# A change to a kernel

A Trainium2 kernel in Tile. Each change is traced through the code before it is run; then its result is given, and at the end why.

## The inputs

From the reference program:

~~~python
D_MODEL = 1024
BATCH = 1
SEQ = 512
DEPTH = 2
GRID_W = 64
CTX_LEN = 256
HEAD_DIM = 64
N_HEADS = D_MODEL // HEAD_DIM
HEADS_A = N_HEADS // 2
HEADS_B = N_HEADS - HEADS_A
GQA_GROUP = 4
KV_A = HEADS_A // GQA_GROUP
KV_B = HEADS_B // GQA_GROUP
WINDOW = 128
Q_BLOCK = 128
HEADS_C = D_MODEL // (2 * HEAD_DIM)
FFN_HIDDEN = ((8 * D_MODEL // 3 + 255) // 256) * 256
ROPE_THETA = 10000.0
EPS = 1e-6
NEG_INF = -1e30
N_EVEN = (DEPTH + 1) // 2
N_ODD = DEPTH // 2
EVEN_IN = (HEADS_A + 2 * KV_A + HEADS_B + 2 * KV_B) * HEAD_DIM
EVEN_OUT = (HEADS_A + HEADS_B) * HEAD_DIM
ODD_IN = 3 * 2 * HEADS_C * HEAD_DIM
ODD_OUT = HEADS_C * 2 * HEAD_DIM
kernel_name = "hybrid_dit_window_axial_diff_prefix"
_drawn_inputs = setup_inputs
def setup_inputs(seed: int = 0) -> dict:
    key = jax.random.key(seed)
    ks = jax.random.split(key, 26)
    f32 = jnp.float32
    def nrm(k, shape, s):
        return jax.random.normal(k, shape, f32) * s
    def gain(k, shape):
        return 1.0 + 0.02 * jax.random.normal(k, shape, f32)
    D, F, d = D_MODEL, FFN_HIDDEN, HEAD_DIM
    return {
        "x": nrm(ks[0], (BATCH, SEQ, D), 1.0),
        "c": nrm(ks[1], (BATCH, D), 1.0),
        "ctx": nrm(ks[2], (BATCH, CTX_LEN, D), 1.0),
        "c_ctx": nrm(ks[3], (D,), 1.0),
        "mod_w": nrm(ks[4], (DEPTH, D, 6 * D), 0.5 * D ** -0.5),
        "mod_b": nrm(ks[5], (DEPTH, 6 * D), 0.02),
        "norm_mix_w": gain(ks[6], (DEPTH, D)),
        "norm_ffn_w": gain(ks[7], (DEPTH, D)),
        "ev_w_in": nrm(ks[8], (N_EVEN, D, EVEN_IN), D ** -0.5),
        "ev_w_out": nrm(ks[9], (N_EVEN, EVEN_OUT, D), EVEN_OUT ** -0.5),
        "ev_qn_a": gain(ks[10], (N_EVEN, d)),
        "ev_kn_a": gain(ks[11], (N_EVEN, d)),
        "ev_qn_b": gain(ks[12], (N_EVEN, d)),
        "ev_kn_b": gain(ks[13], (N_EVEN, d)),
        "ev_sink_a": nrm(ks[14], (N_EVEN, HEADS_A), 0.5),
        "od_w_in": nrm(ks[15], (N_ODD, D, ODD_IN), D ** -0.5),
        "od_w_out": nrm(ks[16], (N_ODD, ODD_OUT, D), ODD_OUT ** -0.5),
        "od_qn": gain(ks[17], (N_ODD, d)),
        "od_kn": gain(ks[18], (N_ODD, d)),
        "od_lq1": nrm(ks[19], (N_ODD, d), 0.1),
        "od_lk1": nrm(ks[20], (N_ODD, d), 0.1),
        "od_lq2": nrm(ks[21], (N_ODD, d), 0.1),
        "od_lk2": nrm(ks[22], (N_ODD, d), 0.1),
        "od_subln": gain(ks[23], (N_ODD, 2 * d)),
        "ffn_w_in": nrm(ks[24], (DEPTH, D, 2 * F), D ** -0.5),
        "ffn_w_out": nrm(ks[25], (DEPTH, F, D), F ** -0.5),
    }
def setup_inputs(seed=0):
    import zlib
    import numpy as np
    out = dict(_drawn_inputs(seed))
    spreads = {}
    factors = {'norm_mix_w': 8.0,
     'norm_ffn_w': 6.625,
     'ev_qn_a': 8.0,
     'ev_kn_a': 8.0,
     'ev_qn_b': 8.0,
     'ev_kn_b': 8.0,
     'ev_sink_a': 8.0,
     'od_qn': 8.0,
     'od_kn': 8.0,
     'od_lq1': 8.0,
     'od_lk1': 8.0,
     'od_lq2': 37.516,
     'od_lk2': 8.0,
     'od_subln': 197.35}
    for name, (base, spread) in spreads.items():
        noise = np.random.default_rng([zlib.crc32(name.encode()), seed]).standard_normal(out[name].shape)
        drawn = base * np.exp(spread * noise) if base else spread * noise
        out[name] = __import__('jax').numpy.asarray(drawn.astype(out[name].dtype))
    for name, factor in factors.items():
        out[name] = (out[name] * factor).astype(out[name].dtype)
    return out
~~~

## The kernel

This version passes the check below. Parts that the changes do not touch are left out, as marked.

~~~python
import math
from contextlib import ExitStack, contextmanager
import numpy as np
import concourse.bass as bass
import concourse.tile as tile
from concourse import mybir
from concourse._compat import with_exitstack
F32 = mybir.dt.float32
F32R = mybir.dt.float32r
BF16 = mybir.dt.bfloat16
AF = mybir.ActivationFunctionType
ALU = mybir.AluOpType
AX = mybir.AxisListType
AP = bass.AP
P = 128
D = 1024
KT = D // P
SEQ = 512
CTX = 256
NT = (SEQ + CTX) // P
NTX = SEQ // P
TOK = SEQ + CTX
HD = 64
FFN = 2816
NF = FFN // P
EPS = 1e-6
NEG = -1e30
GRID_W = 64
THETA = 10000.0
CTX_FIRST = (4, 5, 0, 1, 2, 3)
WBUF = 5
PBUF = 4
MODS0 = (0, 2, 2, 0)
LAM_INIT = 0.8 - 0.6 * math.exp(-0.3)
C_ID, C_S2, C_ONE, C_S4 = 0, 128, 130, 258
C_N = C_S4 + 4
def swap_pairs(ap):
    dims = [list(d) for d in ap.ap]
    step, n = dims[-1]
    return AP(ap.tensor, ap.offset + step, dims[:-1] + [[2 * step, n // 2], [-step, 2]])
def bc(ap, pos, n):
    dims = [list(d) for d in ap.ap]
    return AP(ap.tensor, ap.offset, dims[:pos] + [[0, n]] + dims[pos:])
def dram_rows(ap, n=P):
    return AP(ap.tensor, ap.offset, [[0, n]] + [list(d) for d in ap.ap])
@with_exitstack
def backbone(es: ExitStack, tc: tile.TileContext, x, c, ctx, c_ctx, mod_w, mod_b, norm_mix_w, norm_ffn_w,
# ... lines 48 to 51 left out
    PSUM = bass.MemoryType.PSUM
    cp = es.enter_context(tc.tile_pool(name="cp", bufs=1))
    keep = es.enter_context(tc.tile_pool(name="keep", bufs=1))
    small = es.enter_context(tc.tile_pool(name="small", bufs=6))
    dram = es.enter_context(tc.tile_pool(name="dram", bufs=1, space=bass.MemoryType.DRAM))
    p_1 = es.enter_context(tc.tile_pool(name="p_1", bufs=1, space=PSUM))
    p_sc = None
    turn = {"acc": 0, "tr": 0, "sum": 0}
    def phase_pool(name, side="left", **kw):
        return tc.tile_pool(name=name, bufs=1, side=side, reuse_waits="tile", **kw)
    class Pool:
        def __init__(self, name, side="left", **kw):
            self.cm = phase_pool(name, side, **kw)
            self.pool = self.cm.__enter__()
        def close(self):
            self.cm.__exit__(None, None, None)
    def raw_tile(shape, name):
        return keep.tile(shape, F32, name=name, tag="raw", bufs=2)
    def acc_tile(name, n=512, one=None):
        if one is None:
            one = turn["acc"] = 1 - turn["acc"]
        return p_1.tile([P, 512], F32, name=name, tag=f"acc{one}")[:, :n]
    def z_tile(name, shape):
        return acc_tile(name).rearrange("p (k c) -> p k c", c=P)
    def tr_tile(name, shape, dt=F32, one=None):
        if one is None:
            one = turn["tr"] = 1 - turn["tr"]
        return p_1.tile(shape, dt, name=name, tag=f"tr{one}")
    @contextmanager
    def behind(*names):
        with ExitStack() as st:
            for name in names:
                if name in turn:
                    st.enter_context(tc.issue_after(turn[name].ins))
            yield
    def f32(ap):
        return ap.bitcast(F32)
    cst = cp.tile([P, C_N], F32, name="cst")
    nc.sync.dma_start(cst, consts)
    start = Pool("start")
    rows = start.pool.tile([48, P], F32, name="rows")
# ... lines 93 to 96 left out
    brows = start.pool.tile([96, P], F32, name="brows")
    nc.scalar.dma_start(brows, mod_b.rearrange("l (k p) -> (l k) p", p=P))
    ident = cst[:, C_ID:C_ID + P]
    identr = cp.tile([P, P], F32R, name="identr")
    nc.scalar.copy(identr, ident)
    identb = cp.tile([P, P], BF16, name="identb")
    nc.scalar.copy(identb, ident)
    maskb = cp.tile([P, 2, P], BF16, name="maskb")
    mk = start.pool.tile([P, 2, P], F32, name="mk")
    nc.scalar.dma_start(mk, masks)
    nc.scalar.copy(maskb, mk)
    neghalf = cp.tile([P, 8], F32, name="neghalf")
# ... lines 109 to 112 left out
    cols = cp.tile([P, 48], F32, name="cols")
# ... lines 114 to 116 left out
    bcol = cp.tile([P, 2, 6, KT], F32, name="bcol")
    nc.vector.tensor_copy(bcol.rearrange("p l j k -> p (l j k)"), pb)
    s_pad = cp.tile([P, KT, 32], F32, name="s_pad")
# ... lines 120 to 122 left out
    def rsqrt(ss, n, inv, tag):
        r = small.tile([P, n], F32, name="rs_" + tag, tag="rs_" + tag)
        nc.gpsimd.tensor_scalar(r, ss, inv, EPS, ALU.mult, ALU.add)
        nc.gpsimd.tensor_tensor(r, r, neghalf[:, :n], ALU.pow)
        return r
    modc = [cp.tile([P, 6, KT, 2], F32, name=f"modc{l}") for l in range(2)]
    aff = [cp.tile([P, 2, KT, 2], F32, name=f"aff{l}") for l in range(2)]
    def mod_chunk(l, part, n, new_tile, pool, bank, wide=None, room=("modr", 1)):
        width, pieces = 256, 2
        c0 = part * D + n * width
        ps = p_1.tile([P, width], F32, name="mod", tag=bank) if wide is None else \
            wide.pool.tile([P, 1024], F32, name="mod", tag="sc", bufs=2)[:, :width]
        kp = KT // pieces
        for pc in range(pieces):
            w = new_tile([P, kp, width], "modw")
            nc.sync.dma_start(
                w, mod_w[l, pc * kp * P:(pc + 1) * kp * P, c0:c0 + width].rearrange("(j p) n -> p j n", p=P))
            for a in range(kp):
                k = pc * kp + a
                j = k % 4
                nc.tensor.matmul(ps[32 * j:32 * j + 32, :], s_pad[:, k, :], w[:, a, :],
                                 start=k < 4, stop=k >= 4, tile_position=(0, 32 * j))
        r = pool.tile([P, width], F32, name="modr", tag=room[0], bufs=room[1])
        nc.scalar.copy(r, ps)
        nb = width // P
        k0, k1 = n * nb, (n + 1) * nb
        pc2 = p_1.tile([P, nb, 2], F32, name="modcol", tag=bank)
        for b in range(nb):
            nc.tensor.matmul(pc2[:, b, :], r[:, b * P:(b + 1) * P], sel2, start=True, stop=True)
        add_mod(l, part, k0, k1, pc2, 2)
    def mods_by_pool(chunks, pool, bank=None):
        width = 256
        def bank_tile(name, shape):
            return tr_tile(name, shape) if bank is None else p_1.tile(shape, F32, name=name, tag=bank)
        all_accs = []
        for l, part, n, streams in chunks:
            c0 = part * D + n * width
            accs = [pool.tile([P, width], F32, name="ma", tag="ma", bufs=4) for _ in range(streams)]
            for pc in range(2):
                w = pool.tile([P, 4, width], F32, name="modw", tag="mw", bufs=2)
                nc.sync.dma_start(
                    w, mod_w[l, pc * 4 * P:(pc + 1) * 4 * P, c0:c0 + width].rearrange("(j p) n -> p j n", p=P))
                for i, acc in reversed(list(enumerate(accs))):
                    pr = pool.tile([P, 4, width], F32, name="modp", tag="mp", bufs=1) if i else w
                    for k in range(4):
                        kk = 8 * i + 4 * pc + k
                        nc.scalar.activation(pr[:, k], w[:, k], AF.Copy, scale=cols[:, kk:kk + 1])
                    nc.gpsimd.tensor_add(pr[:, 0:2], pr[:, 0:2], pr[:, 2:4])
                    if pc == 0:
                        nc.gpsimd.tensor_add(acc, pr[:, 0], pr[:, 1])
                    else:
                        nc.gpsimd.tensor_add(pr[:, 0], pr[:, 0], pr[:, 1])
                        nc.gpsimd.tensor_add(acc, acc, pr[:, 0])
            all_accs.extend(accs)
        def finish():
            ps = bank_tile("modrow", [P, width])
            for j, acc in enumerate(all_accs):
                nc.tensor.matmul(ps[32 * j:32 * j + 32, :], cst[:, C_ONE:C_ONE + 32], acc, start=True, stop=True,
                                 tile_position=(0, 32 * j))
            m = len(all_accs)
            r = all_accs[0]
            nc.scalar.copy(r[:32 * m], ps[:32 * m])
            ps = bank_tile("modcol", [P, 2, m])
            for b in range(2):
                nc.tensor.matmul(ps[:, b, :], r[:32 * m, b * P:(b + 1) * P], cst[:32 * m, C_S4:C_S4 + m],
                                 start=True, stop=True)
            i = 0
            for l, part, n, streams in chunks:
                add_mod(l, part, 2 * n, 2 * n + 2, ps[:, :, i:i + streams], streams)
                i += streams
        return finish
    def add_mod(l, part, k0, k1, ps, streams):
        mc = modc[l][:, part, k0:k1, 0:streams]
        nc.vector.tensor_tensor(mc, ps, bc(bcol[:, l, part, k0:k1], 2, streams), ALU.add)
        if part in (1, 4):
            f = 0 if part == 1 else 1
            w0 = 16 + 16 * f + 8 * l
            nc.vector.scalar_tensor_tensor(aff[l][:, f, k0:k1, 0:streams], mc, 1.0,
                                           bc(cols[:, w0 + k0:w0 + k1], 2, streams), ALU.add, ALU.mult)
    gmem = {}
    def gate_mem(l, part, i, bank=None):
        ps = tr_tile("gps", [KT, P]) if bank is None else p_1.tile([KT, P], F32, name="gps", tag=bank)
        nc.tensor.transpose(ps, modc[l][:, part, :, i], ident)
        row = small.tile([KT, P], F32, name="grow", tag="grow", bufs=2)
        nc.vector.tensor_copy(row, ps)
        mem = gmem[l, part, i] = dram.tile([KT, P], F32, name="gmem", tag=f"gmem{l}{part}{i}")
        nc.sync.dma_start(mem, row)
    def gate_row(l, part, i, pool):
        if (l, part, i) not in gmem:
            gate_mem(l, part, i)
        g = pool.tile([P, D], F32, name=f"g{i}", tag=f"g{i}")
        with tc.issue_after(turn["load"].ins):
            nc.sync.dma_start(g, dram_rows(gmem[l, part, i].rearrange("k p -> (k p)")))
        return g
    hT = [[keep.tile([P, KT, SEQ], F32R, name=f"hT{j}", tag=f"hT{j}"), None] for j in range(2)]
    def ctx_room(shape, dtype, name):
        return [keep.tile(shape, dtype, name=f"{name}{j}", tag=f"hTc{j}") for j in range(2)]
    def open_ctx():
        for j, new in enumerate(ctx_room([P, KT, TOK - SEQ], F32R, "hTc")):
            hT[j][1] = new
    open_ctx()
    def cols_T(j, s0, s1):
        return hT[j][0][:, :, s0:s1] if s1 <= SEQ else hT[j][1][:, :, s0 - SEQ:s1 - SEQ]
    def tile_T(j, t):
        return cols_T(j, t * P, (t + 1) * P)
    def norm_steps(t, xt, l, f, pool, tags=(("nh", 2), ("nhc", 2)), room=None, bank=tr_tile, to=None):
        i = 0 if t < NTX else 1
        h, hc = room or (pool.tile([P, KT, P], F32, name=name, tag=tag, bufs=n)
                         for name, (tag, n) in zip(("nh", "nhc"), tags))
        halves = hc if isinstance(hc, list) else [hc[:, 0:4], hc[:, 4:8]]
        ss = small.tile([P, 1], F32, name="nss", tag="nss")
# ... lines 234 to 236 left out
        turn[f"scaled{t}"] = nc.scalar.activation(h, xt, AF.Copy, scale=r)
        yield
        for g in range(2):
            pt = bank("npt", [P, 4, P])
            for k in range(4):
                turn["npt"] = nc.tensor.transpose(pt[:, k, :], h[:, 4 * g + k, :], ident)
# ... lines 243 to 252 left out
            (nc.gpsimd if g else nc.vector).tensor_sub(lo, halves[g], f32(hi))
    def norm_hT(*args, **kw):
        with tc.high_priority(300):
            for _ in norm_steps(*args, **kw):
                pass
    def unit(pool, views, shape, bufs, name, sub=None, new_tile=raw_tile):
        raw = new_tile(shape, name + "r")
        for dst, src in views(raw):
            turn["load"] = nc.sync.dma_start(dst, src)
        p_hi, p_lo = pool if isinstance(pool, tuple) else (pool, pool)
        hi = p_hi.tile(shape, F32R, name=name + "h", tag="whi", bufs=bufs)
        lo = p_lo.tile(shape, F32R, name=name + "l", tag="wlo", bufs=bufs)
        nc.scalar.copy(hi, raw)
        (sub or nc.vector).tensor_sub(lo, raw, f32(hi))
        return hi, lo
    def load_x(t, back=False):
        xt = keep.tile([P, D], F32, name=f"x{t}", tag="xo", bufs=6)
        src, t0 = (out if back else x, t) if t < NTX else (ctx, t - NTX)
        nc.sync.dma_start(xt, src[0, t0 * P:(t0 + 1) * P, :])
        return xt
    def rope_tables(pool, wq, wk):
        rp = raw_tile([P, NTX, 2, HD], "rp")
        nc.sync.dma_start(rp, rope)
        w = pool.tile([P, 2, HD], F32, name="rw", tag="rw")
# ... lines 277 to 279 left out
        tb = pool.tile([P, 2, NTX, 2, HD], F32, name="rt", tag="rt")
# ... lines 281 to 287 left out
    def head_tables(pool, wq, wk, nq, nk):
# ... lines 289 to 291 left out
        w = pool.tile([P, 2, 2, HD], F32, name="rw", tag="rw")
# ... lines 293 to 297 left out
        tb = pool.tile([P, NTX, 2, n, HD], F32, name="rt", tag="rt")
        wc = pool.tile([P, n, HD], F32, name="rc", tag="rc")
# ... lines 300 to 305 left out
    def rotate_all(raw, h0, n, t, wc, tb, pool):
        sq = pool.tile([P, n * HD], F32, name="sq", tag="qz", bufs=2)
        nc.scalar.activation(sq, raw, AF.Square)
        ss = small.tile([P, n], F32, name="qss", tag="qss")
        nc.vector.tensor_reduce(ss, sq.rearrange("p (h d) -> p h d", d=HD), AX.X, ALU.add)
        r = rsqrt(ss, n, 1.0 / HD, "q")
        y = pool.tile([P, n, HD], F32, name="qy", tag="qy", bufs=2)
# ... lines 313 to 316 left out
        z = pool.tile([P, n, HD], F32, name="qz", tag="qz", bufs=2)
# ... lines 318 to 322 left out
    def rotate(raw, nq, nk, t, w, tb, pool):
        n = nq + nk
        sq = pool.tile([P, n * HD], F32, name="sq", tag="qz", bufs=2)
        nc.scalar.activation(sq, raw, AF.Square)
        ss = small.tile([P, n], F32, name="qss", tag="qss")
        nc.vector.tensor_reduce(ss, sq.rearrange("p (h d) -> p h d", d=HD), AX.X, ALU.add)
        r = rsqrt(ss, n, 1.0 / HD, "q")
        y = pool.tile([P, n, HD], F32, name="qy", tag="qy", bufs=2)
        rh = raw.rearrange("p (h d) -> p h d", d=HD)
        parts = [p for p in ((0, 0, nq), (1, nq, nk)) if p[2]]
# ... lines 333 to 336 left out
        z = pool.tile([P, n, HD], F32, name="qz", tag="qz", bufs=2)
# ... lines 338 to 344 left out
    def project(ps, t, ws, c0, c1, ks=range(KT)):
        hs = [tile_T(j, t) for j in range(2)]
        for k in ks:
            whi, wlo = ws[k // 2]
            a, b = whi[:, k % 2, c0:c1], wlo[:, k % 2, c0:c1]
            nc.tensor.matmul(ps, hs[0][:, k, :], a, start=k == 0, stop=False)
            nc.tensor.matmul(ps, hs[0][:, k, :], b, start=False, stop=False)
            nc.tensor.matmul(ps, hs[1][:, k, :], a, start=False, stop=k == KT - 1)
    def residual(xt, ps, g, n, pool=None, eng=nc.vector, rb=2):
        tmp = ps if pool is None else pool.tile([P, 512], F32, name="rtmp", tag="rtmp", bufs=rb)
        nc.vector.tensor_mul(tmp, ps, g[:, n * 512:(n + 1) * 512])
        eng.tensor_add(xt[:, n * 512:(n + 1) * 512], xt[:, n * 512:(n + 1) * 512], tmp)
    def split(pool, src, shape, tag, bufs):
        hi = pool.tile(shape, F32R, name=tag + "h", tag=tag + "h", bufs=bufs)
        lo = pool.tile(shape, F32R, name=tag + "l", tag=tag + "l", bufs=bufs)
        turn[tag] = nc.scalar.copy(hi, src), nc.vector.tensor_sub(lo, src, f32(hi))
        return hi, lo
    def weights0(b, wp, sub, new_tile=raw_tile):
        qc, kc, vc = ((b * 256, 512 + 64 * b, 640 + 64 * b) if b < 2 else
                      (768 + (b - 2) * 256, 1280 + 64 * (b - 2), 1408 + 64 * (b - 2)))
        ws = []
        for u in range(4):
            def views(raw, u=u):
                for c0, c1, s in ((0, 256, qc), (256, 320, kc), (320, 384, vc)):
                    yield raw[:, :, c0:c1], ev_w_in[0, u * 256:(u + 1) * 256, s:s + c1 - c0].rearrange(
                        "(j p) n -> p j n", p=P)
            ws.append(unit(wp, views, [P, 2, 384], WBUF, "wi", sub, new_tile))
        return ws
    def tables0(j, tabs, wp):
        tabs[j] = rope_tables(wp, *((ev_qn_a[0], ev_kn_a[0]) if j == 0 else (ev_qn_b[0], ev_kn_b[0])))
    def in_proj0(b, ws, tabs, wp, st, qp):
        wc, tb = tabs[b // 2]
        kT = st.tile([P, 2, TOK], F32R, name="kT", tag="kT")
        vv = st.tile([P, NT, HD], F32, name="vv", tag="vv")
# ... lines 379 to 381 left out
        for t in CTX_FIRST:
            ps = acc_tile("inps", 384, one=0) if b else p_sc.pool.tile([P, 1024], F32, name="inps", tag="sc", bufs=2)[:, :384]
# ... lines 384 to 386 left out
            raw = wp.tile([P, 384], F32, name="qkv", tag="qkv", bufs=2)
# ... lines 388 to 391 left out
            qd = wp.tile([P, 4, 2, HD], F32R, name="qd", tag="qd", bufs=2)
            nc.scalar.copy(qd[:, :, 0, :], y[:, 0:4])
            nc.vector.tensor_sub(qd[:, :, 1, :], y[:, 0:4], f32(qd[:, :, 0, :]))
            kd = wp.tile([P, 2, 2, HD], F32R, name="kd", tag="kd", bufs=2)
# ... lines 396 to 400 left out
            def late(t=t, qd=qd, kd=kd):
                pt = tr_tile("qpt", [P, 4, P], F32R)
                for h in range(4):
                    nc.tensor.transpose(pt[:, h, :], qd[:, h].rearrange("p a d -> p (a d)"), identr)
                qt = qp.tile([P, 4, P], F32R, name="qt", tag="qt", bufs=6)
                nc.scalar.copy(qt, f32(pt))
                qs[t] = qt
                pk = tr_tile("kpt", [P, 2, P], F32R)
                for j in range(2):
                    nc.tensor.transpose(pk[:, j, :], kd[:, j].rearrange("p a d -> p (a d)"), identr)
                nc.scalar.copy(kT[:, :, t * P:(t + 1) * P], f32(pk))
# ... lines 412 to 414 left out
    def attend0(b, t, state, o_t, sink, negsink, mp):
# ... lines 416 to 432 left out
        P4 = mp.tile([P, 4, TOK], F32, name="Pt", tag="Pt", bufs=2)
        Pt = [P4[:, h, :] for h in range(4)]
        for hp in range(2):
            nm = small.tile([P, 2], F32, name="nm", tag="nm")
            sm = small.tile([P, 2], F32, name="sm", tag="sm")
            hs = 4 * b + 2 * hp
            for hh in range(2):
                sc = p_sc.pool.tile([P, 1024], F32, name="sc", tag="sc", bufs=2)
# ... lines 441 to 450 left out
                if isA:
                    mx = small.tile([P, 1], F32, name="mx", tag="mx")
# ... lines 453 to 458 left out
            if isA:
                es_ = small.tile([P, 2], F32, name="es", tag="es")
# ... lines 461 to 463 left out
            rc = small.tile([P, 2], F32, name="rc", tag="rc")
# ... lines 465 to 486 left out
    def neg_lambda(mp):
        lqk = mp.tile([HD, 4], F32, name="lqk")
        for j, a in enumerate((od_lq1, od_lk1, od_lq2, od_lk2)):
            nc.sync.dma_start(lqk[:, j:j + 1], a.rearrange("o d -> d o"))
        lpr = mp.tile([HD, 2], F32, name="lpr")
# ... lines 492 to 495 left out
        lex = mp.tile([P, 2], F32, name="lex")
        nc.scalar.activation(lex, lps, AF.Exp)
        nlam = mp.tile([P, 1], F32, name="nlam")
# ... lines 499 to 501 left out
    def in_proj1(h, tabs, wp, st, wh, qp, late):
# ... lines 503 to 505 left out
            def views(raw, u=u):
                for j in range(3):
                    yield raw[:, :, j * P:(j + 1) * P], od_w_in[
                        0, u * 256:(u + 1) * 256, j * D + h * P:j * D + (h + 1) * P].rearrange(
                        "(j p) n -> p j n", p=P)
            ws.append(unit(wh, views, [P, 2, 384], WBUF, "wi", nc.gpsimd if h or u % 2 else nc.vector))
        kT = st.tile([P, 2, TOK], F32R, name="kT", tag="kT")
        vv = st.tile([P, NT, P], F32, name="vv", tag="vv")
# ... lines 514 to 516 left out
        if h == 0:
            for t in (4, 0):
                two = p_sc.pool.tile([P, 2, 512], F32, name="inps", tag="sc", bufs=2)
# ... lines 520 to 526 left out
        for t in CTX_FIRST:
# ... lines 528 to 535 left out
            raw = wp.tile([P, 384], F32, name="qkv", tag="qkv", bufs=4)
# ... lines 537 to 541 left out
            if nq:
                qd = wp.tile([P, 2, 2, 2, HD], F32R, name="qd", tag="qd", bufs=3)
# ... lines 544 to 546 left out
            kd = wp.tile([P, 2, 2, HD], F32R, name="kd", tag="kd", bufs=3)
# ... lines 548 to 551 left out
            def transposes(t=t, nq=nq, qd=qd if nq else None, kd=kd):
                if nq:
# ... lines 554 to 557 left out
                    qt = qp.tile([P, 2, 2, P], F32R, name="qt", tag="qt", bufs=5)
# ... lines 559 to 568 left out
    def attend1(h, t, state, o_t, nlam, subln, mp):
        qs, kT, vv = state
        mx = small.tile([P, 2], F32, name="mx", tag="mx")
        sm = small.tile([P, 2], F32, name="sm", tag="sm")
        E = []
        for a in range(2):
            sc = p_sc.pool.tile([P, 1024], F32, name="sc", tag="sc", bufs=2)
# ... lines 576 to 581 left out
            e = mp.tile([P, TOK], F32, name="e", tag="e", bufs=PBUF)
            nc.scalar.activation(e, s, AF.Exp, bias=mx[:, a:a + 1], accum_out=sm[:, a:a + 1])
            E.append(e)
        rc = small.tile([P, 2], F32, name="rc", tag="rc")
        nc.vector.reciprocal(rc, sm)
        rt = small.tile([P, 1], F32, name="rt", tag="rt")
# ... lines 588 to 592 left out
        for g0, m in ((0, 4), (4, 2)):
# ... lines 594 to 596 left out
            PT = mp.tile([P, 4, P], F32, name="PT", tag="PT", bufs=3)
# ... lines 598 to 606 left out
        ss = small.tile([P, 1], F32, name="oss", tag="oss")
        o1 = mp.tile([P, P], F32, name="o1", tag="o1", bufs=2)
# ... lines 609 to 611 left out
    def out_units(wp, w_out, subs=(nc.gpsimd,), rooms=(raw_tile,)):
        ws = []
        for k in range(KT):
            def views(raw, k=k):
                yield raw, w_out[0, k * P:(k + 1) * P, :]
            ws.append(unit(wp, views, [P, D], 8, "wo", subs[k % len(subs)], rooms[k % len(rooms)]))
        return ws
    class OutProj:
        def __init__(self, l, ws, o_t, xs, pool):
            self.l, self.ws, self.o_t, self.xs, self.g = l, ws, o_t, xs, {}
            for i in range(2 if l == 0 else 1):
                self.g[i] = gate_row(l, 2, i, pool)
        def operand(self, t):
# ... lines 625 to 631 left out
            for q in range(2):
# ... lines 633 to 637 left out
                nc.vector.tensor_sub(olo[:, 4 * q:4 * q + 4], pt, f32(ohi[:, 4 * q:4 * q + 4]))
        def sums(self, t, bank=None, pool=None, add=nc.vector):
            ohi, olo = tile_T(0, t), tile_T(1, t)
            for n in range(2):
                ps = acc_tile("ops", one=bank)
                for k in range(KT):
                    a, b = (z[:, n * 512:(n + 1) * 512] for z in self.ws[k])
                    nc.tensor.matmul(ps, ohi[:, k, :], a, start=k == 0, stop=False)
                    nc.tensor.matmul(ps, ohi[:, k, :], b, start=False, stop=False)
                    nc.tensor.matmul(ps, olo[:, k, :], a, start=False, stop=k == KT - 1)
                residual(self.xs[t], ps, self.g[0 if t < NTX else 1], n, pool, add, 1)
    PRODUCTS = {"P1": ("G1", "B11", 0), "P2": ("G2", "B21", 2), "P3": ("S4", "B22", 1), "P4": ("U2", "T4", 0),
                "P5": ("S1", "T1", 1), "P6": ("S2", "T2", 0), "P7": ("S3", "T3", 0)}
    QUARTERS = ("G1", "U1", "G2", "U2")
    def block_order(first_half, second_half, hooks=None):
        order = [(0, w + "1") for w in QUARTERS] + [first_half, (1, "P1"), (1, "P2")]
        order += [(0, w + "2") for w in QUARTERS] + [second_half] + [(1, p) for p in ("P5", "P6", "P3", "P7")]
        for f in range(2, NF):
            order += [(f, "P1"), (f, "P5"), (f - 1, "P4")] + [(f, p) for p in ("P6", "P2", "P7", "P3")]
            order += (hooks or {}).get(f, [])
        return order + [(NF - 1, "P4")]
    def raw_quarters():
        wide = []
        def first_raw(name):
            i = QUARTERS.index(name) % 2
            if not i:
                wide.append(raw_tile([P, 2, 4, P], "wr"))
            return wide[-1][:, i]
        return first_raw
    def gate_up_blocks(l, N, H, order, first_raw, next_raw, ring, ahead, early, tmp, deep, hid, singles, z, after, done=None):
        raw, sums, ops, psum, tmps = {}, {}, {}, {}, {}
        def uses(f, p):
            return p[:2] if p in plain else PRODUCTS[p][0]
        plain = [w + th for w in QUARTERS for th in "12"]
        steps = [s for s in order if not callable(s)]
        last = {(f, uses(f, p)): i for i, (f, p) in enumerate(steps)}
        need = list(dict.fromkeys((f, uses(f, p)) for f, p in steps))
        loaded = 0
        def load(f):
            nonlocal loaded
            while loaded <= min(f, NF - 1):
                for name in QUARTERS:
                    c0 = loaded * P + (FFN if name[0] == "U" else 0)
                    u = int(name[1]) - 1
                    w = raw[loaded, name] = (first_raw if loaded == 0 else next_raw)(name)
                    turn["load"] = nc.sync.dma_start(
                        w, ffn_w_in[l, u * 512:(u + 1) * 512, c0:c0 + P].rearrange("(j p) n -> p j n", p=P))
                loaded += 1
# ... lines 686 to 701 left out
        def operand(n):
            source(n + 1)
            if n < len(need):
                w = raw[need[n]]
                hi, lo = early[n] if n < len(early) else (
                    ring.tile([P, 4, P], F32R, name=name, tag=name, bufs=ahead) for name in ("wbh", "wbl"))
# ... lines 708 to 715 left out
        def bank(f, i):
            if (f, i) not in psum:
                b = i if isinstance(i, int) else i[0]
                psum[f, i] = z("pz") if b == 2 else singles.pool.tile([P, 512], F32, name=f"p{b}", tag=f"p{b}", bufs=2)
            return psum[f, i]
        def product(f, p):
# ... lines 722 to 734 left out
            def copied(tag):
                c = tmps[f, tag] = tmp.tile([P, N], F32, name=tag, tag=tag, bufs=deep)
                nc.scalar.copy(c, ps)
            def small_tile():
                return tmp.tile([P, N], F32, name="c2", tag="c2", bufs=1)
            def gates():
                if (f, "cg") not in tmps:
                    tmps[f, "cg"] = tmp.tile([P, 2 * N], F32, name="cg", tag="cg", bufs=deep)
                return tmps[f, "cg"]
# ... lines 744 to 786 left out
    def split_into(to, src):
        hi, lo = to
        nc.scalar.copy(hi, src)
        nc.vector.tensor_sub(lo, src, f32(hi))
    def way_out0(xs, hidm, pool, places_w, places_h, hooks, done):
        held = 2
        g = [gate_row(0, 5, i, pool) for i in range(2)]
        for p, tiles in enumerate(((4, 5, 0), (1, 2, 3))):
            banks = [singles.pool.tile([P, 512], F32, name="dps", tag=tag, bufs=2) for tag in ("p0", "p0", "p1", "p1")]
            banks += [p_1.tile([P, 512], F32, name="dps", tag=tag) for tag in (("tr0", "tr1"), ("acc0", "acc1"))[p]]
            places = [(t, n) for t in tiles for n in range(2)]
            ready = {}
            raws = raw_tile([P, len(places_w), 3, P], "hr") if not p else None
            def ready_hid(f):
                def views(raw):
                    yield raw, ffn_w_out[0, f * P:(f + 1) * P, :]
                early = not p and f < len(places_w)
                raw = raws[:, f] if early else pool.tile([P, 3, P], F32, name="hr", tag="hr", bufs=3)
                for a, b, t in ((0, 2, 4), (2, 3, 0)) if not p else ((0, 3, 1),):
                    nc.sync.dma_start(raw[:, a:b], hidm[f][:, t * P:(t + b - a) * P].rearrange("p (t c) -> p t c", c=P))
                if early:
                    wr = raw_tile([P, D], "wdr")
                    turn["load"] = nc.sync.dma_start(wr, ffn_w_out[0, f * P:(f + 1) * P, :])
                    w, h = places_w[f], places_h[f]
                    split_into(w, wr.rearrange("p (k c) -> p k c", k=4))
                else:
                    w = [z.rearrange("p (k c) -> p k c", k=4) for z in unit(pool, views, [P, D], 3, "wd")]
                    h = [pool.tile([P, 3, P], F32R, name=name, tag=name, bufs=3) for name in ("hdh", "hdl")]
                split_into(h, raw)
                ready[f] = h, w
            def sums(f, i):
                (t, n), ps = places[i], banks[i]
                hh, hl = (z[:, tiles.index(t)] for z in ready[f][0])
                a, b = (z[:, 2 * n:2 * n + 2, :] for z in ready[f][1])
                nc.tensor.matmul(ps, hh, a, start=f == 0, stop=False)
                nc.tensor.matmul(ps, hh, b, start=False, stop=False)
                nc.tensor.matmul(ps, hl, a, start=False, stop=f == NF - 1)
            for f in range(NF - held):
                ready_hid(f)
                for i in range(len(places)):
                    sums(f, i)
                for call in hooks.get((p, f), ()):
                    call()
            for f in range(NF - held, NF):
                ready_hid(f)
            for i, (t, n) in enumerate(places):
                for f in range(NF - held, NF):
                    sums(f, i)
                residual(xs[t], banks[i], g[0 if t < NTX else 1], n)
                done(t, n)
    def way_out1(xs, hidr, pool, places_w, places_h):
        banks = [p_1.tile([P, 512], F32, name="dps", tag=tag) for tag in ("tr0", "tr1", "acc0", "acc1")]
        banks += [singles.pool.tile([P, 512], F32, name="dps", tag=tag, bufs=2) for tag in ("p0", "p0", "p1", "p1")]
        places = [(t, n) for t in range(NTX) for n in range(2)]
        held = 4
        ready = {}
        def ready_hid(f):
            def views(raw):
                yield raw, ffn_w_out[1, f * P:(f + 1) * P, :]
# ... lines 846 to 851 left out
            else:
                w = [z.rearrange("p (k c) -> p k c", k=4) for z in unit(pool, views, [P, D], 5, "wd")]
                h = [pool.tile([P, 2, SEQ // 2], F32R, name=name, tag=name, bufs=5) for name in ("hdh", "hdl")]
                split_into(h, hidr[f].rearrange("p (k c) -> p k c", k=2))
            ready[f] = h, w
        def sums(f, i):
            (t, n), ps = places[i], banks[i]
            hh, hl = (z[:, t // 2, t % 2 * P:(t % 2 + 1) * P] for z in ready[f][0])
            a, b = (z[:, 2 * n:2 * n + 2, :] for z in ready[f][1])
            nc.tensor.matmul(ps, hh, a, start=f == 0, stop=False)
            nc.tensor.matmul(ps, hh, b, start=False, stop=False)
            nc.tensor.matmul(ps, hl, a, start=False, stop=f == NF - 1)
# ... lines 864 to 876 left out
        def __init__(self):
            self.new = self.last = None
        def push(self, gen):
            self.flush()
            self.new, self.last = gen, self.new
            next(gen)
            if self.last:
                next(self.last)
        def step(self):
            next(self.new)
            self.flush()
        def flush(self):
            for _ in self.last or ():
                pass
            self.last = None
        def end(self):
            self.flush()
            for _ in self.new:
                pass
    class Staggered:
        def __init__(self):
            self.last = ()
        def push(self, gen):
            next(gen)
            self.flush()
            self.last = gen
        def flush(self):
            for _ in self.last:
                pass
            self.last = ()
    def start_tile(shape, name):
        return start.pool.tile(shape, F32, name=name, tag="mw", bufs=6)
    def start_mod(n):
        for part in range(2):
            mod_chunk(0, part, n, raw_tile if n == 3 and part == 0 else start_tile, start.pool, f"acc{part}", p_sc)
# ... lines 912 to 917 left out
    xT = start.pool.tile([P, KT, TOK], F32, name="xT")
    for t in CTX_FIRST:
        h = start.pool.tile([P, D], F32, name="nh", tag="nh", bufs=2)
        ss = small.tile([P, 1], F32, name="nss", tag="nss")
# ... lines 922 to 944 left out
    at = Pool("mix0")
    sink = at.pool.tile([P, 8], F32, name="sink")
    nc.sync.dma_start(sink, dram_rows(ev_sink_a[0]))
    negsink = at.pool.tile([P, 8], F32, name="negsink")
# ... lines 949 to 953 left out
    for _ in proj:
        pass
    o_t = [keep.tile([P, KT, P], F32, name=f"o{t}", tag="xo", bufs=6) for t in range(NT)]
    att = Pairs()
    for b in range(4):
        order = CTX_FIRST if b < 3 else tuple(range(NT))
# ... lines 960 to 1019 left out
    b2 = [[blk.pool.tile([P, 4, half], F32R, name=f"b{kh + 1}2{j}") for j in range(2)] for kh in range(2)]
    rh = [rawh.pool.tile([P, 4, half], F32, name=f"rawh{kh}") for kh in range(2)]
    wide = rawh.pool.tile([P, 4 * half], F32, name="nhs")
    first = rawh.pool.tile([P, 2, 4, P], F32R, name="first")
    nc.scalar.activation(small.tile([P, 1], F32, name="nss", tag="nss"), neghalf[:, 0:1], AF.Silu)
    norms = {}
    for t in range(nh_tiles, NT):
        h = wide[:, :D].rearrange("p (k c) -> p k c", c=P)
        c0 = (t - nh_tiles) * P
        norms[t] = norm_steps(t, xs[t], 0, 1, None, room=(h, [z[:, :, c0:c0 + P] for z in rh]),
                              bank=tr_tile if t < NT - 1 else z_tile, to=lambda j, g, c0=c0: b2[g][j][:, :, c0:c0 + P])
        with tc.high_priority(300):
            if t < NT - 1:
                for _ in norms[t]:
                    pass
            else:
                next(norms[t])
    opa.close()
    wp.close()
# ... lines 1039 to 1043 left out
    t13 = [[blkt.pool.tile([P, 4, half], F32R, name=f"t{i}{j}") for j in range(2)] for i in (1, 3)]
    t2 = [z.rearrange("p k c -> p (k c)")[:, :4 * half].rearrange("p (k c) -> p k c", c=half)
          for z in ctx_room([P, KT, TOK - SEQ], F32R, "hTt")]
    H = {f"B{kh + 1}1": [hT[j][0][:, 4 * kh:4 * kh + 4, 0:half] for j in range(2)] for kh in range(2)}
    H |= {"B12": b2[0], "B22": b2[1], "T1": t13[0], "T2": t2, "T3": t13[1], "T4": b2[0]}
    mods0 = []
    def differences():
        t1 = wide.rearrange("p (k c) -> p k c", c=half)
        (h11, l11), (b12, b22) = (f32(z) for z in H["B11"]), rh
        with tc.high_priority(300):
            for _ in norms[NT - 1]:
                pass
            nc.vector.tensor_sub(t1, b12, h11)
            nc.gpsimd.tensor_sub(b12, b22, b12)
# ... lines 1058 to 1062 left out
    def last_difference():
        h21, l21 = (f32(z) for z in H["B21"])
        b22 = rh[1]
        with tc.high_priority(300):
            nc.vector.tensor_sub(b22, h21, b22)
            nc.vector.tensor_add(b22, b22, l21)
            split_into(H["T4"], b22)
        rawh.close()
        mods0.append(Pool("mods0"))
    hidm = [dram.tile([P, TOK], F32, name=f"hidm{f}", tag=f"hidm{f}") for f in range(NF)]
    stage = {}
    def hid_stage(f):
        if f not in stage:
            stage[f] = tmp.pool.tile([P, TOK], F32, name="hid", tag="hid", bufs=1)
        return stage[f]
    def hid_store(f):
        nc.sync.dma_start(hidm[f], stage.pop(f))
    def one_z(name):
        return acc_tile(name, one=0)
    def mod_by_pe(n):
        def call():
            pool = mods0[0].pool
            mod_chunk(0, 5, n, lambda shape, name: pool.tile(shape, F32, name=name, tag="mw", bufs=2), pool, "acc1",
                      room=("ma", 4))
            if n == 3:
                for i in range(2):
                    gate_mem(0, 5, i, "acc1")
        return call
    waiting = []
    def mod_start(chunks, pool, bank):
        return lambda: waiting.append(mods_by_pool(chunks, pool().pool, bank))
    def mod_end(*parts):
        def call():
            waiting.pop(0)()
            for part in parts:
                gate_mem(1, part, 0, "acc1")
        return call
    def next_raw0(name):
        return ring.pool.tile([P, 4, P], F32, name="wr", tag="wr", bufs=6)
    rest = [(1, part, n, 2 if part < 2 else 1) for part in range(6) for n in range(4)]
    groups = [rest[2 * i:2 * i + 2] for i in range(4)] + [rest[8 + 4 * i:12 + 4 * i] for i in range(4)]
    hooks = {f: [mod_by_pe(f - 2)] for f in range(2, 6)}
    for i, f in enumerate((6, 9, 12, 15, 18)):
        hooks.setdefault(f, []).append(mod_start(groups[i], lambda: mods0[0], "acc1"))
        hooks.setdefault(f + 2, []).append(mod_end(*((2,) if i == 4 else ())))
    with tc.manual_schedule(engines={mybir.EngineType.PE}):
        gate_up_blocks(0, half, H, block_order(differences, last_difference, hooks), raw_quarters(), next_raw0, ring.pool, 6,
                       [(first[:, 0], first[:, 1])], tmp.pool, 1, hid_stage, singles, one_z, "scaled4", hid_store)
        tmp.close()
        ring.close()
        blkt.close()
        mods0[0].close()
        blk.close()
        out0 = Pool("out0")
        mods1 = Pool("mods1", "right")
        late_norms = {}
        def finish_norm(t):
            def call():
                with tc.high_priority(300):
                    for _ in late_norms[t]:
                        pass
            return call
        def done0(t, n):
            if n == 0:
                return
            if t < NTX:
                nc.sync.dma_start(out[0, t * P:(t + 1) * P, :], xs[t])
            late_norms[t] = norm_steps(t, xs[t], 1, 0, out0.pool, (("nh", 2), ("nhc", 1)))
            if t in (4, 5, 0):
                with tc.high_priority(300):
                    next(late_norms[t])
        hooks = {(0, 1): [mod_start(groups[5], lambda: mods1, "acc1")], (0, 6): [mod_end()],
                 (0, 7): [mod_start(groups[6], lambda: mods1, "acc1")], (0, 12): [mod_end()],
                 (0, 13): [mod_start(groups[7], lambda: mods1, "acc1")], (0, 19): [mod_end(5), mods1.close, open_ctx],
                 (1, 2): [finish_norm(4)], (1, 3): [finish_norm(5)], (1, 4): [finish_norm(0)]}
        way_out0(xs, hidm, out0.pool, [[z[:, :, 0:256] for z in H[b]] for b in ("B11", "B21")],
                 [[z[:, j].rearrange("p (t c) -> p t c", c=P) for z in t2] for j in range(2)], hooks, done0)
    with tc.high_priority(300):
        for t in (1, 2, 3):
            for _ in late_norms[t]:
                pass
    singles.close()
    p_sc = Pool("p_sc1", space=PSUM)
# ... lines 1146 to 1148 left out
    whi = Pool("whi", "right")
# ... lines 1150 to 1153 left out
    at = Pool("mix1")
    subln = at.pool.tile([P, P], F32, name="subln")
# ... lines 1156 to 1161 left out
    def stream():
        for h in range(8):
            proj = in_proj1(h, tabs, wp.pool, states[(7 - h) % 3].pool, wh, at.pool, late)
            state[h] = next(proj)
            yield from proj
    tiles = stream()
    emitted = 0
    def emit(n):
        nonlocal emitted
        while emitted < min(n, 8 * NT):
            next(tiles)
            emitted += 1
    emit(NT)
    o_t = [keep.tile([P, D], F32, name=f"o{t}", tag="xo", bufs=6) for t in range(NTX)]
    xs = [None] * NTX
    for h in range(8):
        for t in range(NTX):
            att.push(attend1(h, t, state[h], o_t, nlam, subln, at.pool))
            if h == 7 and t == 0:
# ... lines 1181 to 1188 left out
                ws = out_units(wp.pool, od_w_out, (nc.gpsimd, nc.vector), (raw_tile, raw_tile, lambda shape, name:
                               opa.pool.tile(shape, F32, name=name, tag="wor", bufs=1)))
# ... lines 1191 to 1204 left out
    def slot(name, pool, shape=(P, 4, SEQ), dtype=F32):
        return pool.pool.tile(list(shape), dtype, name=name, tag="hid", bufs=3)
    nc.scalar.activation(small.tile([P, 1], F32, name="nss", tag="nss"), neghalf[:, 0:1], AF.Silu)
    rh = [slot(f"rawh{kh}", low) for kh in range(2)]
    first = [slot("first0", low, (P, 4, 4, P), F32R)]
    nh = ctx_room([P, 2, KT, P], F32, "nroom")
    norms = []
    for t in range(NTX):
        norms.append(norm_steps(t, xs[t], 1, 1, None, room=(nh[t // 2][:, t % 2], [z[:, :, t * P:(t + 1) * P] for z in rh]),
                                bank=tr_tile if t < 3 else z_tile))
# ... lines 1215 to 1228 left out
    def hid_group(f):
        new = slot("hid", high if f in (0, 16, 20) else low)
        hidr.update({f + j: new[:, j] for j in range(4)})
    tc2 = ctx_room([P, KT, TOK - SEQ], F32R, "hTt")
    t1 = [hop.pool.tile([P, 4, half], F32R, name=f"t1{j}") for j in range(2)]
    cut = lambda z, kh, th: z[:, 4 * kh:4 * kh + 4, half * th:half * (th + 1)]
    whole = [hT[j][0] for j in range(2)]
    H = {f"B{kh + 1}{th + 1}": [cut(z, kh, th) for z in whole] for kh in range(2) for th in range(2)}
    H |= {"T1": t1, "T2": [z[:, 0:4, :] for z in tc2], "T3": [z[:, 4:8, :] for z in tc2], "T4": H["B12"]}
    b11, b12, b21, b22 = (z[:, :, half * th:half * (th + 1)] for z in rh for th in range(2))
    def differences():
        with tc.high_priority(300):
            for _ in norms[3]:
                pass
            for name, dst, a, b, eng in (("T1", b11, b12, b11, nc.vector), ("T2", b11, b22, b11, nc.vector),
                                         ("T3", b12, b22, b12, nc.gpsimd), ("T4", b21, b21, b11, nc.vector)):
                eng.tensor_sub(dst, a, b)
                if name != "T4":
                    split_into(H[name], dst)
    def last_difference():
        with tc.high_priority(300):
            split_into(H["T4"], b21)
    def hid_room(f):
        if f not in hidr:
            hid_group(f)
        return hidr[f]
    early = [(z[:, 2 * j], z[:, 2 * j + 1]) for z in first for j in range(2)]
    first_raw = raw_quarters()
    def next_raw(name):
        return ring.pool.tile([P, 4, P], F32, name="wr", tag="wr", bufs=8)
# ... lines 1259 to 1295 left out
_INS = ["x", "c", "ctx", "c_ctx", "mod_w", "mod_b", "norm_mix_w", "norm_ffn_w",
# ... lines 1297 to 1299 left out
_OUTS = [((1, SEQ, D), "float32")]
def kernel(**inputs):
# ... lines 1302 to 1307 left out
    arrays, args = {}, []
    for name in _INS:
        a = np.ascontiguousarray(inputs[name])
        arrays[f"in_{name}_dram"] = a
        args.append(nc.dram_tensor(f"in_{name}_dram", a.shape, _mybir.dt.from_np(a.dtype), kind="ExternalInput").ap())
    for i, (shape, dtype) in enumerate(_OUTS):
        dt = _mybir.dt.from_np(np.dtype(dtype))
        args.append(nc.dram_tensor(f"out_{i}_dram", shape, dt, kind="ExternalOutput").ap())
# ... lines 1316 to 1321 left out
~~~

## The check

Each version is built for the chip and then run in the instruction-level simulator with its race detector on. The run must end, and the outputs must be finite and agree with the reference within bounds. A version can fail by a data race, a semaphore race, a deadlock, NaN or inf, wrong values, a read of memory that it has not written, or a refusal by the build. The simulator fills memory that was never written with NaN and refuses most reads of bytes that still belong to an earlier tile. Tile gives a tile its slot at its first write; tiles of one tag take their slots in the order in which the code first writes them, while other ready work may be reordered; a deadlock over slots is found when the kernel is built.

## Change 1, to the kernel above

~~~diff
--- before.py
+++ after.py
@@ -127,7 +127,7 @@
         return r
     modc = [cp.tile([P, 6, KT, 2], F32, name=f"modc{l}") for l in range(2)]
     aff = [cp.tile([P, 2, KT, 2], F32, name=f"aff{l}") for l in range(2)]
-    def mod_chunk(l, part, n, new_tile, pool, bank, wide=None, room=("modr", 1)):
+    def mod_steps(l, part, n, new_tile, pool, bank, wide=None, room=("modr", 1)):
         width, pieces = 256, 2
         c0 = part * D + n * width
         ps = p_1.tile([P, width], F32, name="mod", tag=bank) if wide is None else \
@@ -144,12 +144,16 @@
                                  start=k < 4, stop=k >= 4, tile_position=(0, 32 * j))
         r = pool.tile([P, width], F32, name="modr", tag=room[0], bufs=room[1])
         nc.scalar.copy(r, ps)
+        yield
         nb = width // P
         k0, k1 = n * nb, (n + 1) * nb
         pc2 = p_1.tile([P, nb, 2], F32, name="modcol", tag=bank)
         for b in range(nb):
             nc.tensor.matmul(pc2[:, b, :], r[:, b * P:(b + 1) * P], sel2, start=True, stop=True)
         add_mod(l, part, k0, k1, pc2, 2)
+    def mod_chunk(*args, **kw):
+        for _ in mod_steps(*args, **kw):
+            pass
     def mods_by_pool(chunks, pool, bank=None):
         width = 256
         def bank_tile(name, shape):
@@ -182,6 +186,7 @@
             m = len(all_accs)
             r = all_accs[0]
             nc.scalar.copy(r[:32 * m], ps[:32 * m])
+            yield
             ps = bank_tile("modcol", [P, 2, m])
             for b in range(2):
                 nc.tensor.matmul(ps[:, b, :], r[:32 * m, b * P:(b + 1) * P], cst[:32 * m, C_S4:C_S4 + m],
@@ -190,7 +195,7 @@
             for l, part, n, streams in chunks:
                 add_mod(l, part, 2 * n, 2 * n + 2, ps[:, :, i:i + streams], streams)
                 i += streams
-        return finish
+        return finish()
     def add_mod(l, part, k0, k1, ps, streams):
         mc = modc[l][:, part, k0:k1, 0:streams]
         nc.vector.tensor_tensor(mc, ps, bc(bcol[:, l, part, k0:k1], 2, streams), ALU.add)
@@ -653,7 +658,7 @@
         order = [(0, w + "1") for w in QUARTERS] + [first_half, (1, "P1"), (1, "P2")]
         order += [(0, w + "2") for w in QUARTERS] + [second_half] + [(1, p) for p in ("P5", "P6", "P3", "P7")]
         for f in range(2, NF):
-            order += [(f, "P1"), (f, "P5"), (f - 1, "P4")] + [(f, p) for p in ("P6", "P2", "P7", "P3")]
+            order += [(f, "P1"), (f, "P5"), (f - 1, "P4")] + [(f, p) for p in (("P6", "P2", "P3", "P7") if f < NF - 1 else ("P6", "P2", "P7", "P3"))]
             order += (hooks or {}).get(f, [])
         return order + [(NF - 1, "P4")]
     def raw_quarters():
@@ -1079,32 +1084,38 @@
         nc.sync.dma_start(hidm[f], stage.pop(f))
     def one_z(name):
         return acc_tile(name, one=0)
+    waiting = []
     def mod_by_pe(n):
         def call():
             pool = mods0[0].pool
-            mod_chunk(0, 5, n, lambda shape, name: pool.tile(shape, F32, name=name, tag="mw", bufs=2), pool, "acc1",
-                      room=("ma", 4))
-            if n == 3:
-                for i in range(2):
-                    gate_mem(0, 5, i, "acc1")
+            waiting.append(mod_steps(0, 5, n, lambda shape, name: pool.tile(shape, F32, name=name, tag="mw", bufs=2), pool,
+                                     "acc1", room=("ma", 4)))
+            next(waiting[-1])
         return call
-    waiting = []
     def mod_start(chunks, pool, bank):
         return lambda: waiting.append(mods_by_pool(chunks, pool().pool, bank))
-    def mod_end(*parts):
+    def mod_rows():
+        next(waiting[0])
+    def mod_cols():
+        for _ in waiting.pop(0):
+            pass
+    def gates_out(*gates, bank="acc1"):
         def call():
-            waiting.pop(0)()
-            for part in parts:
-                gate_mem(1, part, 0, "acc1")
+            for l, part, i in gates:
+                gate_mem(l, part, i, bank)
         return call
     def next_raw0(name):
         return ring.pool.tile([P, 4, P], F32, name="wr", tag="wr", bufs=6)
     rest = [(1, part, n, 2 if part < 2 else 1) for part in range(6) for n in range(4)]
     groups = [rest[2 * i:2 * i + 2] for i in range(4)] + [rest[8 + 4 * i:12 + 4 * i] for i in range(4)]
-    hooks = {f: [mod_by_pe(f - 2)] for f in range(2, 6)}
+    hooks = {2: [mod_by_pe(0)]}
+    for n in range(1, 4):
+        hooks[n + 2] = [mod_cols, mod_by_pe(n)]
+    hooks[6] = [mod_cols, mod_start(groups[0], lambda: mods0[0], "acc1")]
+    hooks[7] = [gates_out((0, 5, 0), (0, 5, 1))]
     for i, f in enumerate((6, 9, 12, 15, 18)):
-        hooks.setdefault(f, []).append(mod_start(groups[i], lambda: mods0[0], "acc1"))
-        hooks.setdefault(f + 2, []).append(mod_end(*((2,) if i == 4 else ())))
+        hooks.setdefault(f + 2, []).append(mod_rows)
+        hooks[f + 3] = [mod_cols] + ([mod_start(groups[i + 1], lambda: mods0[0], "acc1")] if i < 4 else [])
     with tc.manual_schedule(engines={mybir.EngineType.PE}):
         gate_up_blocks(0, half, H, block_order(differences, last_difference, hooks), raw_quarters(), next_raw0, ring.pool, 6,
                        [(first[:, 0], first[:, 1])], tmp.pool, 1, hid_stage, singles, one_z, "scaled4", hid_store)
@@ -1131,10 +1142,11 @@
             if t in (4, 5, 0):
                 with tc.high_priority(300):
                     next(late_norms[t])
-        hooks = {(0, 1): [mod_start(groups[5], lambda: mods1, "acc1")], (0, 6): [mod_end()],
-                 (0, 7): [mod_start(groups[6], lambda: mods1, "acc1")], (0, 12): [mod_end()],
-                 (0, 13): [mod_start(groups[7], lambda: mods1, "acc1")], (0, 19): [mod_end(5), mods1.close, open_ctx],
-                 (1, 2): [finish_norm(4)], (1, 3): [finish_norm(5)], (1, 4): [finish_norm(0)]}
+        start = [mod_start(groups[i], lambda: mods1, "acc1" if i < 7 else None) for i in (5, 6, 7)]
+        hooks = {(0, 0): [gates_out((1, 2, 0)), start[0]], (0, 6): [mod_rows], (0, 7): [mod_cols, start[1]],
+                 (0, 13): [mod_rows], (0, 14): [mod_cols, start[2]], (1, 0): [mod_rows],
+                 (1, 1): [mod_cols, mods1.close, open_ctx], (1, 2): [gates_out((1, 5, 0), bank=None)],
+                 (1, 4): [finish_norm(4)], (1, 6): [finish_norm(5)], (1, 8): [finish_norm(0)]}
         way_out0(xs, hidm, out0.pool, [[z[:, :, 0:256] for z in H[b]] for b in ("B11", "B21")],
                  [[z[:, j].rearrange("p (t c) -> p t c", c=P) for z in t2] for j in range(2)], hooks, done0)
     with tc.high_priority(300):
~~~

### Trace

1. The hunks, in order.
 - `mod_chunk` becomes generator `mod_steps`, with a `yield` between the row copy and the column matmuls. A wrapper `mod_chunk` drains it.
 - `finish` in `mods_by_pool` gains a `yield`, and `return finish()` hands over a generator.
 - `block_order` swaps P7 and P3 for blocks 2..NF-2.
 - The layer 0 hooks are rebuilt with `waiting`, `mod_rows`, `mod_cols` and `gates_out`. They touch bank tag acc1 and SBUF tags mw, ma, mp and grow.
 - The `way_out0` hooks are retimed. Group 7 uses bank None (tr0/tr1). `mods1.close` and `open_ctx` move to (1, 1), and the norm finishes move to (1, 4), (1, 6) and (1, 8).

2. Is any generator left unrun? `start_mod` still calls `mod_chunk`, whose loop exhausts `mod_steps`. `mod_by_pe` appends its generator and calls `next`, which emits everything up to the copy into `r`. For the groups, `mods_by_pool` emits the accumulations at once. `finish()` emits nothing until `mod_rows`, then `mod_cols` emits the rest.

3. Hook table by hand, NF = 22. Hook 2 starts PE chunk 0. Hooks 3, 4 and 5 run `mod_cols` for chunks 0, 1 and 2, then start 1, 2 and 3. Hook 6 finishes chunk 3 and starts group 0. Hook 7 stores the part 5 gates. The loop gives rows at 8, 11, 14, 17 and 20, and columns at 9, 12, 15, 18 and 21. Assignments at 9, 12, 15, 18 and 21 overwrite no existing key, because rows use f+2 only. Block 21 is the last trip of `range(2, NF)`, so group 4 is finished before `mods0[0].close()`. `waiting` never holds two entries when `waiting[0]` is used.

4. Is acc1 safe across the new gap? After a `yield`, the bank holds a row already read by `nc.scalar.copy`; the column tile takes the tag next. The block's own z tile is `acc_tile(name, one=0)`, acc0. Gates at hook 7 fall between groups, since group 0 rows come at 8. So no earlier tile needs the bank after a later tile takes it.

5. Is `r` lost during the gap? In `mod_by_pe` it is tag ma, 4 buffers. Each `mod_cols` is written ahead of the next chunk or group, so at most one old reader precedes four new accumulators. The reader waits for nothing those accumulators hold. In `finish`, `r` is `all_accs[0]`, and the next group starts only after `mod_cols`. This closes with no circular wait.

6. PSUM in `way_out0`. Pass 0 holds tr0 and tr1 plus four singles, leaving acc1 for `gates_out((1, 2, 0))` at (0, 0), group 5 rows and columns at (0, 6)/(0, 7), and group 6 at (0, 13)/(0, 14). Pass 1 holds acc0 and acc1. Group 7 rows at (1, 0) and columns at (1, 1) use `tr_tile`; those banks are released by pass 0's `residual`, written earlier. The gate at (1, 2) also uses tr. Had group 7 kept acc1 it would wait on pass 1's own sum; the `if i < 7 else None` avoids that.
 The conditional is a separate argument and not part of the lambda body, so `pool()` returns `mods1`.

7. Gate contents. Part 2 of layer 1 is group 4 (`rest[8:12]`), complete at hook 21 before (0, 0). Parts 3, 4 and 5 are groups 5, 6 and 7. The (1, 5, 0) gate follows the group 7 columns. Layer 0 part 5 is complete at hook 6, its gates go out at 7, and `gate_row(0, 5, i, ...)` comes later. Layer 1 parts 0 and 1 (groups 0..3) finish at hook 18, before `late_norms`.

8. `mods1` now lives past the end of pass 0, while out0's nh and nhc first appear there. Does it fit? out0 is about 8 + 4.5 + 24 + 9 + 8 + 4 = 57.5 KiB and mods1 is 4 + 8 = 12 KiB. keep is 32 + 16 + 24 + 8 = 80 KiB, plus small constants. The total is far below the roughly 208 KiB usable.

9. `open_ctx` at (1, 1) precedes `finish_norm(4)` at (1, 4), which writes through `tile_T`. The old `t2` tiles in those slots serve `places_h`, read only in pass 0 for f < 2. Token tile 0 overwrites part of B11/B21, whose use as weight places is likewise pass 0 only.

10. nh has two slots, and the third scaled tile (t=0) waits for norm 4's transposes at (1, 4). Could ScalarE block the splits that PE needs at f = 0..4? Only PE is under `manual_schedule`; the splits are other ready work on other tags (whi, wlo, hdh, hdl) and may be placed ahead. Norm 4 itself needs none of the third tile's results. This closes.

11. `start = [...]` rebinds the name that `start_tile` closes over. The printed callers of `start_tile` belong to `start_mod`, in the opening phase, so no printed later use reads the list as a pool. `start=k < 4` is a keyword and is unaffected.

12. P3 before P7. Bank 0 gathers P1, P6 and P7, and bank 1 gathers P5 and P3. Block 1 of the passing code already runs `("P5", "P6", "P3", "P7")`, so the product code meets P3 before P7 there.
 The new adjacency is P2 then P3: operand G2 then S4. `operand(n)` begins with `source(n + 1)`, so S4's source is prepared before G2 is split. If S4 were built in G2's raw tile, P2 would read a changed weight. In block 1, G2 is split well before S4, so that precedent does not cover this pair. The body of `source` is left out, so the target cannot be settled, and no printed line shows the overwrite.

13. Accumulation flags are unchanged: each mod matmul writes its own quadrant, `start=k < 4`, and the column tiles hold complete single matmuls. By the Trainium skill's PSUM page, a start clears bits and not data, so finished columns in the same bank survive their neighbours' starts.

14. Weighing: bank use, slot lifetimes, hook indices and gate order all close on printed lines. The riskiest new access is group 7's modrow at (1, 0), closed by the `None` bank and pass 0's residual reads. The remaining doubt is the G2/S4 adjacency in unseen `source`; if it failed it would give wrong values. The forecast is a pass.

Verdict before the run: it passes the check (chance of passing: 73 in 100).

### Result

The version passed the check.

## Why change 1 passed

A near version deadlocked:

~~~text
DeadlockException: Deadlock detected!
Tile modrow_9645 (needed by I-9646, InstMatmult from kernel.py::184) is waiting for a slot of tag 'acc1' of pool 'p_1' (bufs=1); all of that tag's slots are held by dps_9614.
Tile nh_9601 (needed by I-9604, InstActivation from kernel.py::240) is waiting for a slot of tag 'nh' (without tag= or offset=, a tile's tag is its name) of pool 'out0' (bufs=2); all of that tag's slots are held by nh_9552, nh_9576.
Tile hdh_9765 (needed by I-9767, InstTensorCopy from kernel.py::794) is waiting for a slot of tag 'hdh' (without tag= or offset=, a tile's tag is its name) of pool 'out0' (bufs=3); all of that tag's slots are held by hdh_9659, hdh_9699, hdh_9735.
[cut]
~~~

From that version to this one:

~~~diff
--- before.py
+++ after.py
@@ -1100,8 +1100,8 @@
         for _ in waiting.pop(0):
             pass
-    def gates_out(*gates):
+    def gates_out(*gates, bank="acc1"):
         def call():
             for l, part, i in gates:
-                gate_mem(l, part, i, "acc1")
+                gate_mem(l, part, i, bank)
         return call
     def next_raw0(name):
@@ -1143,8 +1143,8 @@
                 with tc.high_priority(300):
                     next(late_norms[t])
-        start = [mod_start(groups[i], lambda: mods1, "acc1") for i in (5, 6, 7)]
+        start = [mod_start(groups[i], lambda: mods1, "acc1" if i < 7 else None) for i in (5, 6, 7)]
         hooks = {(0, 0): [gates_out((1, 2, 0)), start[0]], (0, 6): [mod_rows], (0, 7): [mod_cols, start[1]],
                  (0, 13): [mod_rows], (0, 14): [mod_cols, start[2]], (1, 0): [mod_rows],
-                 (1, 1): [mod_cols, mods1.close, open_ctx], (1, 2): [gates_out((1, 5, 0))],
+                 (1, 1): [mod_cols, mods1.close, open_ctx], (1, 2): [gates_out((1, 5, 0), bank=None)],
                  (1, 4): [finish_norm(4)], (1, 6): [finish_norm(5)], (1, 8): [finish_norm(0)]}
         way_out0(xs, hidm, out0.pool, [[z[:, :, 0:256] for z in H[b]] for b in ("B11", "B21")],
~~~

The easiest place to break is group 7's late row at `(1, 0): [mod_rows]`. By then pass 1 of `way_out0` has allocated its last two `dps` tiles from `("acc0", "acc1")`. `sums(0, i)` has written all six banks before the hook is called. The `acc1` tile is free only after its `residual`, which follows the sums of f = 20 and 21. PE is under `manual_schedule`, so those sums stand behind the row matmul in PE order.

The near version passed "acc1" for group 7. Its message names this: `modrow_9645` waits for the one `acc1` slot, held by `dps_9614`. The `hdh` wait is likely a consequence, as PE no longer frees operands. The `nh` wait likely is too, since norm 4's transposes come only at (1, 4).

This version passes `"acc1" if i < 7 else None`, so `bank_tile` falls to `tr_tile`. Tags tr0 and tr1 held pass 0's last two banks, whose `residual` calls are written before pass 1 begins. `gates_out((1, 5, 0), bank=None)` moves the gate at (1, 2) off `acc1` as well; left there it would have met the same wait (not run alone).

The rule, that a tag's single slot must not be needed before its holder's last use in the fixed PE order, comes from the code and the message.

On a chip. No chip run of this version is shown, and a pass in the simulator leaves that open.

The trace in hindsight. The forecast was right. Step 6 decided it, naming both the wait on pass 1's own sums and the `None` that avoids it.

Step 12 is false in "Bank 0 gathers P1, P6 and P7": `PRODUCTS` gives 0 to P4 too, four products. Step 13 is false in "each mod matmul writes its own quadrant": with `j = k % 4`, eight matmuls share four quadrants, k with k + 4, and the second accumulates.

Step 12's G2/S4 question rested on the left-out body of `source` and the left-out part of `operand`; the pass settles it for the simulator only. Step 10 leaned on the scheduler placing other ScalarE work ahead; the pass settles that the build finds no deadlock. The sums of step 8 recount to 57.5, 12 and 80 KiB.

To carry over. When a helper's PSUM work is moved later inside a manually ordered PE stream, check at each hook which long-lived accumulator holds the single slot of its tag, and whether that holder's last matmul comes after the hook.
